# A change to a kernel

A Trainium2 kernel in raw Bass. Each change is traced through the code before it is run; then its result is given, and at the end why.

## The inputs

From the reference program:

~~~python
D_MODEL = 1024
BATCH = 1
SEQ = 512
DEPTH = 2
DEC_BATCH = 8
DEC_SEQ = 1
PAST_LEN = 4096
PAGE_SIZE = 128
N_META = 16
A_HEADS = 4
A_DK = 128
A_DV = 128
A_QK = A_HEADS * A_DK
A_VW = A_HEADS * A_DV
CONV_W = 4
CHUNK = 64
B_HEADS = 8
B_NOPE = 64
B_ROPE = 32
B_DV = 64
Q_RANK = 384
KV_RANK = 256
ROPE_BASE = 10000.0
Q_BLOCK = 128
ATTN_SCALE = (B_NOPE + B_ROPE) ** -0.5
D_FF = 2816
DN_ALPHA = (2 * DEPTH) ** 0.25
DN_BETA = (8 * DEPTH) ** -0.25
LN_EPS = 1e-5
RMS_EPS = 1e-6
IN_SIZES = (Q_RANK, KV_RANK, B_ROPE, 2 * A_QK, A_VW, A_VW, A_HEADS, A_HEADS, D_MODEL, D_MODEL)
N_IN = sum(IN_SIZES)
kernel_name = "hybrid_mlstm_mla_macaron_deepnorm_step"
F32 = jnp.float32
~~~

The reference program's inputs, by name, type and shape:

~~~text
x_prompt: float32 [1, 512, 1024]
x_sample: float32 [8, 1, 1024]
cache_ckv: float32 [2, 320, 128, 256]
cache_krope: float32 [2, 320, 128, 32]
page_table: int32 [8, 32]
state_C: float32 [2, 8, 4, 128, 128]
state_n: float32 [2, 8, 4, 128]
state_m: float32 [2, 8, 4]
state_conv: float32 [2, 8, 3, 1024]
meta: float32 [16, 1024]
w_in: float32 [2, 1024, 4776]
b_in: float32 [2, 4776]
conv_w: float32 [2, 4, 1024]
conv_b: float32 [2, 1024]
mh_g: float32 [2, 512]
q_norm_g: float32 [2, 384]
kv_norm_g: float32 [2, 256]
w_uq: float32 [2, 384, 8, 96]
w_uk: float32 [2, 256, 8, 64]
w_uv: float32 [2, 256, 8, 64]
w_pa: float32 [2, 512, 1024]
w_pb: float32 [2, 512, 1024]
w_o: float32 [2, 1024, 1024]
ffn1_up: float32 [2, 1024, 5632]
ffn1_down: float32 [2, 2816, 1024]
ffn2_up: float32 [2, 1024, 5632]
ffn2_down: float32 [2, 2816, 1024]
ln_g: float32 [2, 3, 1024]
ln_b: float32 [2, 3, 1024]
~~~

## The kernel

This version passes the check below. Parts that the changes do not touch are left out, as marked.

~~~python
from contextlib import ExitStack
import numpy as np
import concourse.bass as bass
from concourse import mybir
F32 = mybir.dt.float32
F32R = mybir.dt.float32r
BF16 = mybir.dt.bfloat16
I32 = mybir.dt.int32
ALU = mybir.AluOpType
ACT = mybir.ActivationFunctionType
AX = mybir.AxisListType
P = 128
D_MODEL, SEQ, DEPTH, DEC, PAST, PAGE = 1024, 512, 2, 8, 4096, 128
N_META, HA, DK, CONV_W = 16, 4, 128, 4
# ... lines 15 to 21 left out
NP_TOK = N_META + SEQ
TOK = NP_TOK + DEC
# ... lines 24 to 26 left out
CH = 88
NCH = NP_TOK // CH
# ... lines 29 to 50 left out
X_TILES = 2 * KT
SUMS = X_TILES + 2
# ... lines 53 to 74 left out
        before, start = self.base, self.n
# ... lines 76 to 80 left out
def hybrid_decoder_program(nc, A, O):
    ctx = ExitStack()
    with ctx:
        BASE = 16512
        cursor = [BASE]
        def place(name, shape, dt, at=None):
            size = int(np.prod(shape[1:])) * (2 if dt == BF16 else 4)
            size = (size + 31) // 32 * 32
            if at is None:
                at = cursor[0]
                cursor[0] += size
                assert cursor[0] <= 229344, (name, cursor[0])
            return nc.alloc_sbuf_tensor_at(name, shape, dt, offset=at)
# ... lines 94 to 101 left out
        AUX = cursor[0]
        res = place("res", [P, KT, TOK], F32)
        TMP = cursor[0]
        tmp = place("tmp", [P, 2, TOK], F32)
        REG = cursor[0]
        h = place("h", [P, FT, TOK], F32)
        H_HI = cursor[0]
        h_hi = place("h_hi", [P, FT, TOK], F32R)
        REG_END = cursor[0]
        h_lo = place("h_lo", [P, FT, TOK], F32R, REG)
        t_raw = place("t_raw", [P, 4, 4, HT], F32, REG + 14 * TOK * 4)
        T_AT = H_HI + 5344
        t_hi = place("t_hi", [P, 4, 4, HT], F32R, T_AT)
        t_lo = place("t_lo", [P, 4, 4, HT], F32R, T_AT + 16 * HT * 4)
        outs = place("outs", [P, 7, HT], F32, T_AT + 32 * HT * 4)
        assert T_AT + 39 * HT * 4 <= REG_END
        q_sums = place("q_sums", [P, 2, 3, 512], F32, AUX + 1024)
        q_first = place("q_first", [P, 3, 512], F32, REG + 8 * TOK * 4)
        RST = cursor[0]
        rstd = place("rstd", [P, TOK], F32)
        ident = place("ident", [P, P], F32)
        ones = place("ones", [P, P], F32)
        cos_t = place("cos_t", [QK_DIM, TOK], F32)
        sin_t = place("sin_t", [QK_DIM, TOK], F32)
        prm = place("prm", [P, R_END], F32)
        misc_b = place("misc_b", [QK_DIM, 1], F32)
        eps_ln = place("eps_ln", [P, 1], F32)
        eps_rms = place("eps_rms", [P, 1], F32)
        rot_m = place("rot_m", [QK_DIM, QK_DIM], F32)
        ident_b = place("ident_b", [CH, CH], BF16)
        mask_b = place("mask_b", [CH, CH], BF16)
        group_sel = place("group_sel", [P, 32], F32)
        page_rows = place("page_rows", [P, 4 * DEC], I32)
        page_base = place("page_base", [P, 4 * DEC], F32)
        page_sub = place("page_sub", [P, 4 * DEC], F32)
        xt = place("xt", [CH, NCH + 1, D_MODEL], F32, REG)
        yt = place("yt", [CH, NCH + 1, D_MODEL], F32, REG)
        ident_r = place("ident_r", [DEC, DEC], F32R)
        zero_b = place("zero_b", [32, HT], BF16)
        log_dk = place("log_dk", [P, 1], F32)
        x_bias = place("x_bias", [P, KT + 4], F32)
        prm_rows = place("prm_rows", [R_LNG, P], F32, AUX)
# ... lines 144 to 149 stand in the diff
        unit_o = place("unit_o", [P, DEC, 2, KV_RANK], F32, AUX)
        kv_rows = place("kv_rows", [CH, NCH, KV_RANK + ROPE], F32, AUX)
        t = [TMP]
        def small(name, shape, dt=F32):
            size = (int(np.prod(shape[1:])) * 4 + 31) // 32 * 32
            t[0] += size
            assert t[0] <= REG, name
            return place(name, shape, dt, t[0] - size)
        new_rows = small("new_rows", [DEC, KV_RANK + ROPE])
        p_t = small("p_t", [P, 4, P])
        q_cur = small("q_cur", [P, 2, 32])
        qz_cur = small("qz_cur", [P, 4, 32])
        unit_nm = small("unit_nm", [P, DEC, 2])
        unit_l = small("unit_l", [P, DEC, 2])
        t[0] = TMP
        m0 = small("m0", [HA, DEC])
        m_prev = small("m_prev", [HA, NCH])
        m_last = small("m_last", [HA, 1 + DEC])
        smp_bc = small("smp_bc", [P, HA, 3, DEC])
        k_w = small("k_w", [P, HA, DEC])
        n_bh = small("n_bh", [P, DEC, HA])
        n_st = n_bh[:, :, :].rearrange("p b h -> p h b")
        n_in = small("n_in", [DEC * HA, P])
        n_rows = small("n_rows", [DEC * HA, P])
        q_n = small("q_n", [P, HA, DEC])
        np_rows = small("np_rows", [HA, P])
        conv_t = small("conv_t", [P, 2 * HA, DEC])
        conv_s = small("conv_s", [P, 2 * HA, DEC])
        s_den = small("s_den", [P, HA, DEC])
        def at(off):
            assert REG + off <= REG_END
            return REG + off
        T4 = TOK * 4
        cq = place("cq", [P, 3, TOK], F32, at(0))
        ckv = place("ckv", [P, 2, TOK], F32, at(3 * T4))
        misc = place("misc", [QK_DIM, TOK], F32, at(5 * T4))
        og = place("og", [P, HA, TOK], F32, at(6 * T4))
        qk = place("qk", [P, 2 * HA, TOK], F32, at(10 * T4))
        v_tok = place("v_tok", [CH, NCH, HA, DK + 2], F32, at(18 * T4))
        o1 = 18 * T4 + NCH * HA * (DK + 2) * 4
        v_smp = place("v_smp", [DEC, HA, DK], F32, at(o1))
# ... lines 191 to 214 left out
        conv_acc = place("conv_acc", [P, 2, NP_TOK], F32, at(o1 - 8192))
# ... lines 216 to 237 left out
        prob = mla("prob", [CH, 2, NP_TOK])
        o_tok = place("o_tok", [CH, NCH, 2, DV], F32, at(m[0] - 2 * NP_TOK * 4))
# ... lines 240 to 254 left out
        uk = place("uk", [P, 2, HB * NOPE], F32, AUX + 8192)
# ... lines 256 to 270 left out
        ps = ctx.enter_context(nc.psum_tensor("ps", [P, 8, 512], F32))
# ... lines 272 to 297 left out
        x_loaded = [sem(f"x_loaded{part}") for part in "ab"]
# ... lines 299 to 303 left out
        affined, xl_made = sems("affined xl_made")
        st_loaded, convst_turned, convst_read, pre_zeroed = sems("st_loaded convst_turned convst_read pre_zeroed")
# ... lines 306 to 335 left out
        def _(sp):
# ... lines 337 to 345 left out
            sp.dma_start(ident[:], A["ident"]).then_inc(x_loaded[0], 16)
            for part, loaded in enumerate(x_loaded):
                cols = slice(part * D_MODEL // 2, (part + 1) * D_MODEL // 2)
# ... lines 349 to 387 left out
            with sp.Fori(0, DEPTH) as l:
# ... lines 389 to 416 left out
                sp.wait_ge(xl_made, (l * 3 + 2) * X_TILES)
# ... lines 418 to 470 left out
                    sp.dma_start(O["y_prompt"][0, 0:CH - N_META], yt[N_META:CH, 0, :]).then_inc(out_stored, 16)
                elif c < NCH:
                    sp.dma_start(O["y_prompt"][0, c * CH - N_META:(c + 1) * CH - N_META], yt[:, c, :]).then_inc(out_stored, 16)
                else:
                    sp.dma_start(O["y_sample"][:, 0, :], yt[0:DEC, c, :]).then_inc(out_stored, 16)
            sp.wait_ge(out_stored, 16 * (NCH + 1))
            for s in range(4):
                sp.wait_ge(c_stored[s], 16 * 2 * DEPTH)
            sp.wait_ge(st_stored, 16 * 8 * DEPTH)
            sp.wait_ge(kv_stored, 16 * 4 * DEPTH)
        @block.gpsimd
        def _(pool):
            nc.gpsimd.memset(eps_ln[:, :], LN_EPS)
            nc.gpsimd.memset(eps_rms[:, :], RMS_EPS)
            nc.gpsimd.memset(misc_b[:, :], 0.0)
            nc.gpsimd.memset(zero_b[:, :], 0.0)
            nc.gpsimd.memset(log_dk[:, :], float(-0.5 * np.log(DK)))
            nc.gpsimd.memset(ident_b[:, :], 1.0)
            nc.gpsimd.memset(mask_b[:, :], 0.0).then_inc(pool_step, 1)
            pool.wait_ge(pool_step, 1)
            nc.gpsimd.affine_select(out=ident_b[:, :], in_=ident_b[:, :], compare_op=ALU.is_equal, fill=0.0,
                                    base=0, pattern=[[-1, CH]], channel_multiplier=1)
            nc.gpsimd.affine_select(out=mask_b[:, :], in_=mask_b[:, :], compare_op=ALU.is_ge, fill=MASK,
                                    base=0, pattern=[[1, CH]], channel_multiplier=-1).then_inc(const_made, 1)
            nc.gpsimd.dma_start(page_rows[:, :], A["page_of"]).then_inc(idx_loaded, 16)
            nc.gpsimd.dma_start(page_sub[:, :], A["page_sub"]).then_inc(idx_loaded, 16)
            pool.wait_ge(idx_loaded, 32)
            nc.gpsimd.tensor_copy(page_base[:, :], page_rows[:, :]).then_inc(pool_step, 1)
            pool.wait_ge(pool_step, 2)
            nc.gpsimd.tensor_scalar(page_base[:, :], page_base[:, :], 16.0, None, ALU.mult).then_inc(pool_step, 1)
            pool.wait_ge(pool_step, 3)
            nc.gpsimd.tensor_tensor(page_base[:, :], page_base[:, :], page_sub[:, :], ALU.add).then_inc(pool_step, 1)
            pool.wait_ge(pool_step, 4)
            ckv_pages = A["cache_ckv"].rearrange("l n (s t) r -> (l n s) (t r)", s=16)
            kr_pages = A["cache_krope"].rearrange("l n (s t) r -> (l n s) (t r)", s=16)
            with pool.Fori(0, DEPTH) as l:
                nc.gpsimd.tensor_copy(page_rows[:, :], page_base[:, :]).then_inc(idx_made, 1)
                pool.wait_ge(idx_made, l + 1)
# ... lines 509 to 515 stand in the diff
                pool.wait_ge(rms_lo, l * 5 + 5)
                pool.sem_inc(waited, 1)
                nc.gpsimd.memset(q_lat[:, :, :, :], 0.0)
                nc.gpsimd.memset(q_z[:, :, :, :], 0.0)
                nc.gpsimd.memset(v_c[:, :, :, DV:DV + 1], 1.0)
                nc.gpsimd.memset(v_c[:, :, :, DV + 1:DV + 2], 0.0).then_inc(q_zeroed, 1)
                pool.wait_ge(kv_read, l * 7 + 7)
                pool.sem_inc(waited, 1)
                one = bass.ds(l, 1)
                nc.gpsimd.dma_start(uk[:, :, :], A["w_uk"][one].rearrange("o (k p) h d -> p (o k) (h d)", p=P)).then_inc(ukv_loaded, 16)
                def load_unit(u):
                    for half in range(2):
                        for dst, src, n in zip(page_buffer(u % PAGE_BUFFERS), (ckv_pages, kr_pages), (8 * KV_RANK, 8 * ROPE)):
                            nc.gpsimd.indirect_dma_start(dst[:, half * n:(half + 1) * n], None, src,
                                                         bass.IndirectOffsetOnAxis(ap=page_rows[:, 2 * u + half:2 * u + half + 1], axis=0)
                                                         ).then_inc(pg_loaded[u % PAGE_BUFFERS], 16)
                pool.wait_ge(w_used, l * B_ALL + B_MRG + SLOTS)
                pool.sem_inc(waited, 1)
                load_unit(0)
                load_unit(1)
                pool.wait_ge(a_olo, l * 4 + 4 + 1)
                pool.sem_inc(waited, 1)
                load_unit(2)
                load_unit(3)
                for u in range(PAGE_BUFFERS, 2 * DEC):
                    pool.wait_ge(u_out, l * 4 * DEC + 2 * (u - PAGE_BUFFERS) + 2 + 4)
                    pool.sem_inc(waited, 1)
                    load_unit(u)
                pool.wait_ge(u_out, l * 4 * DEC + 2 * (2 * DEC - 1) + 4)
                pool.sem_inc(waited, 1)
                nc.gpsimd.dma_start(uv[:, :, :], A["w_uv"][one].rearrange("o (k p) h d -> p (o k) (h d)", p=P)).then_inc(ukv_loaded, 16)
                pool.wait_ge(u_out, l * 4 * DEC + 4 * DEC + 4)
                pool.sem_inc(waited, 1)
        @block.tensor
        def _(pe):
            mm, turn = nc.tensor.matmul, nc.tensor.transpose
            THREE = ((w_hi, 0), (w_hi, 1), (w_lo, 0))
            def ready(l, k, i=0, per=0):
                pe.wait_ge(lo_made, l * B_ALL + k + i * per + 1 + SLOTS)
            def product(p, k, tiles, m, x, first, last, k0=0, off=0, x_all=None, made=xl_made):
                s = k % SLOTS
                for t_ in range(tiles):
                    if x_all is not None:
                        pe.wait_ge(made, x_all - (KT - 1) + t_)
                    for n, (w, part) in enumerate(THREE):
                        for half in range(2):
                            ins = mm(ps[0:m, 2 * p + half, 0:HT], w[:, s, off + t_ * m:off + t_ * m + m],
                                     x[part][:, k0 + t_, half * HT:(half + 1) * HT],
# ... lines 564 to 568 left out
            for kt in range(KT):
                pe.wait_ge(x_loaded[kt // 4], 64 if kt // 4 else 80)
                if kt >= 4:
                    pe.wait_ge(xl_made, KT + kt - 3)
                col = (kt % 4) * 1024 + 72
                for c in range(NCH + 1):
                    n = CH if c < NCH else DEC
                    ins = turn(psf[:, col + c * CH:col + c * CH + n], xt[0:n, c, kt * P:(kt + 1) * P], ident[0:n, 0:n])
# ... lines 577 to 584 left out
            def mean(m, hf):
                pe.wait_ge(summed, m * 3 + hf + 2)
                for part in range(2):
                    ins = mm(ps[:, 4 + hf, 0:HT], ones[:, :], tmp[:, part, half(hf)], start=part == 0, stop=part == 1)
# ... lines 589 to 598 left out
            def piece(bank, k, tiles, x, hf, first, last, k0=0):
                for t_ in tiles:
                    for n, (w, part) in enumerate(THREE):
                        ins = mm(ps[:, bank, 0:HT], w[:, k % SLOTS, t_ * P:(t_ + 1) * P], x[part][:, k0 + t_, half(hf)],
                                 start=first and t_ == tiles[0] and n == 0, stop=last and t_ == tiles[-1] and n == 2)
                return ins
            def skewed(l, m, tiles):
                made = (m + 1) * X_TILES
                for hf in range(2):
# ... lines 608 to 610 left out
                    for kt in range(KT):
                        pe.wait_ge(xl_made, made + hf * KT + kt + 1)
# ... lines 613 to 631 left out
            def strassen(l, f, k_up):
                ff = l * 2 + f
                def group(r, bank, xs, k0, cols, i, par, first, opened=True):
# ... lines 635 to 638 left out
                    for kt in range(4):
                        for n, (w, part) in enumerate(THREE):
                            ins = mm(ps[:, bank, 0:HT], half_slot(w, r)[:, kt * P:(kt + 1) * P], xs[part][:, k0 + kt, cols],
# ... lines 642 to 676 left out
            def ffn(l, f, k_up, k_dn, x_needed):
# ... lines 678 to 687 left out
                def two_tiles(i):
                    for c, n in enumerate(DOWN_TILES):
                        for nt in range(2):
                            ready(l, k_dn + 12 * i + 2 * c + nt)
                        for t_ in range(n):
                            if i == 0:
                                pe.wait_ge(hl_made, l * 44 + f * FT + 8 * c + t_ + 1 + 2)
                            for nt in range(2):
                                s = (k_dn + 2 * c + nt) % SLOTS
                                for m_, (w, part) in enumerate(THREE):
                                    for hf in range(2):
                                        ins = mm(ps[:, 2 * nt + hf, 0:HT], w[:, s, t_ * P:(t_ + 1) * P], HH[part][:, 8 * c + t_, half(hf)],
# ... lines 700 to 702 left out
                        if i == c == 0:
                            pe.wait_ge(up_joined, (ff + 1) * UP_JOINED)
                            if f == 0:
                                pe.wait_ge(prm_loaded, (l + 1) * 13 * 16)
                                turn(ps[:, 6, 0:R_LNG], prm_rows[:, :], ident[0:R_LNG, 0:R_LNG])
                                turn(ps[:, 6, R_LNG:R_END], prm_rows2[:, :], ident[0:R_END - R_LNG, 0:R_END - R_LNG]).then_inc(prm_turned, 1)
# ... lines 709 to 745 left out
                    keep_warm(0, 20)
            def turn_kv(l, c):
                n = CH if c < NCH else DEC
                sl = slice(c * CH, c * CH + n)
                b = 4 + c % 4
                if c >= 4:
                    pe.wait_ge(kv_read, l * 7 + c - 3)
                for r in range(2):
                    turn(ps[0:n, b, r * P:(r + 1) * P], ckv[:, r, sl], ident[:, :])
                turn(ps[0:n, b, KV_RANK:KV_RANK + ROPE], misc[64:96, sl], ident[64:96, 64:96]).then_inc(kv_turned, 1)
            def mlstm(l):
                pe.wait_ge(proj_read, l * PROJ + 18 + 4)
                for c in range(NCH + 1):
                    n = CH if c < NCH else DEC
                    for h in range(HA):
                        ins = turn(ps[0:n, c, h * P:(h + 1) * P], v_fm[:, h, c * CH:c * CH + n], ident[:, :])
                    ins.then_inc(turned, 1)
                for g in range(2):
                    if g == 1:
                        pe.wait_ge(turned_read, l * 9 + 1)
                    for i in range(4):
                        ins = turn(ps[0:3 + DEC, (7 + g) % 8, i * P:(i + 1) * P], pre[:, 4 * g + i, NP_TOK:NP_TOK + 3 + DEC], ident[:, :])
                    ins.then_inc(turned, 1)
                def gate_part(t_, half, first, last):
                    k = B_QK + 3 * HA + t_
                    if first == 0:
                        if half == 0:
                            ready(l, k)
                        pe.wait_ge(proj_read, l * PROJ + 18 + 2 * t_ + half + 4)
                    for kt in range(first, last):
                        for n, (w, part) in enumerate(THREE):
                            ins = mm(ps[:, 3, 0:HT], w[:, k % SLOTS, kt * P:(kt + 1) * P], XX[part][:, kt, half * HT:(half + 1) * HT],
                                     start=kt == 0 and n == 0, stop=kt == KT - 1 and n == 2)
                    if last == KT:
                        ins.then_inc(w_used if half else tile_made, 1)
                pe.wait_ge(turned_read, l * 9 + 4)
                gate_part(0, 0, 0, KT)
                pe.wait_ge(conv_silu, l * 9 + 9)
                pe.wait_ge(gate_exp, l * 3 + 3)
# ... lines 785 to 793 stand in the diff
                    for h in range(HA):
                        ins = turn(ps[0:CH, 6, h * P:(h + 1) * P], qk[:, HA + h, sl], ident[:, :])
                    ins.then_inc(ch_in, 1)
                    if c:
                        pe.wait_ge(ch_we, (l * NCH + c) * 2)
# ... lines 799 to 805 stand in the diff
                chunk_in(0)
                gate_part(0, 1, 0, KT)
                for c in range(NCH):
                    sm_c, wk_c = (s_m, s_m2)[c % 2], (w_k, w_k2)[c % 2]
                    pe.wait_ge(ch_own, l * NCH + c + 1)
                    pe.wait_ge(ch_we, (l * NCH + c) * 2 + 1)
                    chunk_we(c, 1)
                    if c + 1 < NCH:
                        chunk_in(c + 1)
                    gate_part(1 + c // 2, c % 2, 0, KT)
                    if c:
                        pe.wait_ge(ch_done, l * NCH + c)
                    mm(ps[:, 5, 0:HA * CH], ones[0:CH, :], sm_c[:, :, :], start=True, stop=False, skip_group_check=True)
                    for h in range(HA):
                        mm(state_bank(h), wk_c[:, h, :], v_tok[:, c, h, :], start=True, stop=True, skip_group_check=True)
                    for h in range(HA):
                        mm(ps[:, 4, h * CH:(h + 1) * CH], v_tok[:, c, h, 0:DK], sm_c[:, h, :], start=True, stop=False, skip_group_check=True)
                        if h == 0:
                            pe.wait_ge(ch_mix, l * NCH + c + 1)
                        mm(ps[:, 4, h * CH:(h + 1) * CH], c_st[:, h, 0:DK], q_w[:, h, :], start=False, stop=True, skip_group_check=True)
# ... lines 826 to 834 stand in the diff
                mm(ps[:, 2, 0:HA * DEC], ones[:, :], q_n[:, :, :], start=True, stop=True).then_inc(n_den, 1)
                turn(ps[0:DEC * HA, 3, 0:P], n_bh[:, :, :], ident[:, :]).then_inc(n_den, 1)
                for b in range(DEC + 1):
                    if b < DEC:
                        if b >= 2:
                            pe.wait_ge(c_new, l * DEC + b - 1)
                        row_b = ident_r[:, b:b + 1].to_broadcast([DEC, P])
                        mm(ps[:, 5 + b % 2, :], row_b, v_hi[:, :, :], start=True, stop=False)
                        mm(ps[:, 5 + b % 2, :], row_b, v_lo[:, :, :], start=False, stop=True).then_inc(c_vb, 1)
                        keep_warm(1, 12, 256)
                    if b:
                        pe.wait_ge(c_new, l * DEC + b)
                        for h in range(HA):
                            ins = mm(ps[:, 7, h * DEC + b - 1:h * DEC + b], c_smp[:, (b - 1) % 4, h, :], qk[:, h, NP_TOK + b - 1:NP_TOK + b], start=True, stop=True)
                        ins.then_inc(c_read, 1)
                pe.wait_ge(smp_h, l + 1)
                pe.wait_ge(n_rows_made, l * 2 + 2)
                for h in range(HA):
                    if h >= 2:
                        pe.wait_ge(hn_cent, l * HA + h - 1)
                    for half in range(2):
                        ins = mm(ps[:, 2 * (h % 2) + half, 0:HT], ones[:, :], qk[:, h, half * HT:(half + 1) * HT], start=True, stop=True)
                    ins.then_inc(hn_mean, 1)
                for h in range(HA):
                    pe.wait_ge(hn_sq, l * HA + h + 1)
                    if h >= 2:
                        pe.wait_ge(hn_std, l * HA + h - 1)
                    for half in range(2):
                        ins = mm(ps[:, 4 + 2 * (h % 2) + half, 0:HT], ones[:, :], sq_h[:, h, half * HT:(half + 1) * HT], start=True, stop=True)
                    ins.then_inc(hn_var, 1)
            def mla_prompt(l):
                pe.wait_ge(hal_made, l * HA + HA)
                for i in range(5):
                    pe.wait_ge(rms_sq, l * 5 + i + 1)
                    for half in range(2):
                        ins = mm(ps[:, 2 * (i // 3) + half, 0:HT], ones[:, :], sq_h[:, i % 4, half * HT:(half + 1) * HT], start=i in (0, 3), stop=i in (2, 4))
                    ins.then_inc(rms_sum, 1)
                for half in range(2):
                    ins = mm(ps[0:QK_DIM, 4 + half, 0:HT], rot_m[:, :], misc[:, half * HT:(half + 1) * HT], start=True, stop=True)
# ... lines 874 to 883 left out
                def turn_out(n):
                    pe.wait_ge(a_norm, n)
                    for q in range(NCH):
                        col = 4 * 512 + 72 + q * CH
                        ins = turn(psf[:, col:col + CH], o_tok[:, q, :, :], ident[0:CH, 0:CH])
                    ins.then_inc(a_turned, 1)
                def head_pair(i, first):
# ... lines 891 to 927 left out
                    def turn_probs(n):
# ... lines 929 to 934 left out
                        for kt in range(q + 1):
                            ins = turn(psf[0:CH, col + kt * CH:col + (kt + 1) * CH], prob[:, n % 2, kt * CH:(kt + 1) * CH], ident[0:CH, 0:CH])
# ... lines 937 to 952 left out
                    for c in range(NCH):
                        ins = turn(ps[0:CH, 6 + c // 4, (c % 4) * P:(c % 4 + 1) * P], v_p[:, c * CH:(c + 1) * CH], ident[:, :])
# ... lines 955 to 968 left out
            def mla_samples(l):
# ... lines 970 to 972 left out
                for h in range(HB):
                    for r in range(2):
                        ins = turn(ps[0:NOPE, h // 2, (h % 2) * KV_RANK + r * P:(h % 2) * KV_RANK + (r + 1) * P], uk[:, r, h * NOPE:(h + 1) * NOPE], ident[:, :])
# ... lines 976 to 982 left out
                def turn_q(l, i, h2, q, b):
# ... lines 984 to 986 left out
                    for r in range(2):
                        for j in range(4):
                            o = (4 * q + j) * KV_RANK + r * P
                            ins = turn(ps[:, 2 * (q % 2) + r, j * P:(j + 1) * P], page_buffer(b)[0][:, o:o + P], ident[:, :])
# ... lines 991 to 1007 left out
                def turn_p(n):
                    pe.wait_ge(u_exp, n + 1 + 1)
                    pe.wait_ge(u_tread, n + 1)
                    for q in range(4):
                        ins = turn(ps[:, 7, q * P:(q + 1) * P], prob_u[:, q, :], ident[:, :])
# ... lines 1013 to 1023 left out
                def sequence(l, i, round_, s_, first):
                    for h2 in range(2):
# ... lines 1026 to 1029 left out
                        for half in range(2):
                            if before or half:
                                pe.wait_ge(kr_read, n * 2 + half)
                            for q in (2 * half, 2 * half + 1):
                                ins = turn(ps[:, 4, q * P:(q + 1) * P], page_buffer(b)[1][:, q * P:(q + 1) * P], ident[:, :])
# ... lines 1035 to 1057 left out
                for b in range(DEC):
                    for r in range(2):
                        mm(ps[0:32, 6, b:b + 1], q_lat[:, r, b, :], ckv[:, r, NP_TOK + b:NP_TOK + b + 1], start=r == 0, stop=False)
                    ins = mm(ps[0:32, 6, b:b + 1], q_z[0:QK_DIM, b, 2, :], misc[:, NP_TOK + b:NP_TOK + b + 1], start=False, stop=True)
                ins.then_inc(j_score, 1)
                for part in range(2):
                    turn(ps[0:DEC, 7, part * P:(part + 1) * P], unit_nm[:, :, part], ident[:, :])
                    turn(ps[0:DEC, 7, (2 + part) * P:(3 + part) * P], unit_l[:, :, part], ident[:, :])
                pe.wait_ge(j_sread, l + 1)
                pe.sem_inc(waited, 1)
                turn(ps[0:DEC, 6, 64:96], j_sn[:, :], ident[0:32, 0:32]).then_inc(j_turned, 1)
# ... lines 1069 to 1075 left out
                for part in range(2):
                    ins = turn(ps[:, 4, part * DEC:(part + 1) * DEC], j_m[:, part, :], ident[0:DEC, 0:DEC])
# ... lines 1078 to 1081 left out
                for g in range(2):
                    cols = slice(g * KV_RANK, (g + 1) * KV_RANK)
                    mm(ps[:, 5, cols], j_new[:, 4 * g:4 * g + 4, :], new_rows[:, 0:KV_RANK], start=True, stop=False, skip_group_check=True)
                    for part in range(2):
                        for j in range(4):
                            ins = mm(ps[32 * j:32 * j + 32, 5, cols], j_sel[:, 4 * g + j, part, :], unit_o[:, 4 * g + j, part, :],
                                     start=False, stop=part == 1, skip_group_check=True)
# ... lines 1089 to 1091 left out
                for r in range(2):
                    for g in range(2):
                        ins = turn(ps[:, 4, (2 * r + g) * P:(2 * r + g + 1) * P], j_rows[:, g, r, :], ident[:, :])
# ... lines 1095 to 1104 left out
            with pe.Fori(0, DEPTH) as l:
                ffn(l, 0, B_UP1, B_DN1, l * 3 * X_TILES + X_TILES)
                skewed(l, l * 3, [[(B_IN, 0, KT)], [(B_IN + 1, 0, KT)], [(B_IN + 2, 0, 4), (B_IN + 3, 4, 4)]])
                for tile, parts in enumerate((((0, 0, 8, P),), ((1, 0, 8, P),), ((2, 0, 4, P), (3, 4, 4, P)), ((4, 0, 8, P),), ((5, 0, 8, P),),
# ... lines 1109 to 1111 left out
                    if tile == 3:
                        pe.wait_ge(st_loaded, (l + 1) * 48)
                        pe.sem_inc(waited, 1)
                        for i in range(2 * HA):
                            ins = turn(ps[:, 7, i * 24:(i + 1) * 24], conv_in[:, i * P:(i + 1) * P], ident[0:24, 0:24])
# ... lines 1117 to 1161 left out
            for chunks in (range(4), range(4, NCH + 1)):
                for kt in range(KT):
                    pe.wait_ge(affined, KT + DEPTH * 3 * X_TILES + kt + 1)
                    for c in chunks:
# ... lines 1166 to 1168 left out
                        ins = turn(ps[0:n, 2 * (c % 4) + kt // 4, (kt % 4) * P:(kt % 4 + 1) * P], res[:, kt, c * CH:c * CH + n], ident[:, :])
# ... lines 1170 to 1172 left out
        def _(act):
# ... lines 1174 to 1188 left out
            for kt in range(KT):
                col = (kt % 4) * 1024 + 72
                act.wait_ge(tile_made, kt + 1)
                if kt == 0:
                    f(ident_r[:, :], ident[0:DEC, 0:DEC], ACT.Copy)
# ... lines 1194 to 1196 left out
            def norm(l, k, refill):
# ... lines 1198 to 1200 left out
                def squares(hf):
                    for nt in range(KT):
                        act.wait_ge(centered, m * X_TILES + hf * KT + nt + 1)
# ... lines 1204 to 1211 left out
                def rounded(hf, tiles):
                    for nt in tiles:
                        act.wait_ge(normed, m * X_TILES + hf * KT + nt + 1)
# ... lines 1215 to 1290 left out
                f(outs[:, O_M1, :], ps[:, 4, 0:HT], ACT.Copy).then_inc(up_read, 1)
                upper(1)
                group_done(Q2, i, 1)
                down_hi(0)
                group_done(Q1, i, 1)
                down_hi(1)
                upper(2)
                upper(3)
                group_done(A12, i, 1)
                f(outs[:, O_G1, :], ps[:, 4, 0:HT], ACT.Silu).then_inc(up_read, 1)
                for t_ in range(4, 8):
                    upper(t_)
                group_done(A22, i, 1)
                down_hi(2)
                act.wait_ge(up_joined, ff * UP_JOINED + p * 7 + 2 + S_C12)
                f(outs[:, O_C12, :], outs[:, O_C12, :], ACT.Silu).then_inc(up_read, 1)
                group_done(Q4, i, 1)
                down_hi(3)
                for t_ in range(8, FT):
                    upper(t_)
                if f_ == 0:
                    act.wait_ge(prm_turned, l + 1)
                    f(prm[:, :], ps[:, 6, 0:R_END], ACT.Copy).then_inc(prm_ready, 1)
                tables(EXP_LN)
                for j in range(3 * (KT - 1)):
                    hi(l, k_dn + j + 4)
                norm(l, 2 * f_, k_dn + 3 * KT)
            def conv_out_silu(l, i):
                act.wait_ge(conv_done, l * 9 + i + 1)
                f(qk[:, i, 0:NP_TOK], conv_acc[:, i % 2, :], ACT.Silu, bias=prm[:, R_CONVB + i:R_CONVB + i + 1]).then_inc(conv_silu, 1)
            def in_projection(l):
                for tile, (blocks, dst, bias) in enumerate((
                        ((0,), cq[:, 0, :], prm[:, 0:1]), ((1,), cq[:, 1, :], prm[:, 1:2]), ((2, 3), cq[:, 2, :], prm[:, 2:3]),
                        ((4,), ckv[:, 0, :], prm[:, 3:4]), ((5,), ckv[:, 1, :], prm[:, 4:5]), ((6, 7), misc[:, :], misc_b[:, :]))):
                    for k in blocks:
                        hi(l, B_IN + k + 4)
                    used(l, B_IN + blocks[-1])
                    f(two(dst), pair(tile % 4, QK_DIM if tile == 5 else P), ACT.Identity, bias=bias).then_inc(proj_read, 1)
                    if tile == 2:
# ... lines 1330 to 1335 stand in the diff
                f(row_we[:, 0, :], row_we[:, 0, :], ACT.Ln, bias=ones[0:HA, 0:1]).then_inc(gate_f, 1)
                act.wait_ge(pre_zeroed, l + 1)
                for t_ in range(3 * HA):
                    if t_ == 3:
                        tables(SILU)
                    hi(l, B_QK + t_ + 4)
                    used(l, B_QK + t_)
                    bias = prm[:, R_QK + t_:R_QK + t_ + 1]
                    dst = two(pre[:, t_, 3:3 + TOK]) if t_ < 8 else two(v_fm[:, t_ % 4, :])
                    f(dst, pair((6 + t_) % 4), ACT.Identity, bias=bias).then_inc(proj_read, 1)
                    if 3 <= t_ < 11:
                        conv_out_silu(l, t_ - 3)
                act.wait_ge(conv_done, l * 9 + 9)
                f(qk[:, :, NP_TOK:TOK], conv_s[:, :, :], ACT.Silu).then_inc(conv_silu, 1)
                tables(EXP_LN)
            def mlstm(l):
                act.wait_ge(gate_rows, l + 1)
                f(row_we[:, 0, :], row_we[:, 0, :], ACT.Exp).then_inc(gate_exp, 1)
                f(row_we[:, 1, :], row_we[:, 1, :], ACT.Exp, scale=-1.0).then_inc(gate_exp, 1)
                f(row_a[:, NP_TOK:TOK], row_a[:, NP_TOK:TOK], ACT.Exp, bias=log_dk[0:HA, 0:1]).then_inc(gate_exp, 1)
                for c in range(NCH + 1):
                    act.wait_ge(turned, l * 9 + c + 1)
                    n = CH if c < NCH else DEC
                    src = ps[0:n, c, :].rearrange("p (h d) -> p h d", h=HA)
                    if c == NCH:
                        f(v_hi[:, :, :], src, ACT.Copy)
                    f(v_tok[:, c, :, 0:DK] if c < NCH else v_smp[:, :, :], src, ACT.Copy).then_inc(turned_read, 1)
                for g in range(2):
                    act.wait_ge(turned, l * 9 + 8 + g)
                    f(conv_out[:, g * 512:(g + 1) * 512], ps[0:3 + DEC, (7 + g) % 8, :], ACT.Copy).then_inc(turned_read, 1)
                def gate_out(t_, half):
                    if half:
                        used(l, B_QK + 3 * HA + t_)
                    else:
                        act.wait_ge(tile_made, KT + l * HALF_TILES + 1 + t_ + 1)
                    f(og[:, t_, half * HT:(half + 1) * HT], ps[:, 3, 0:HT], ACT.Identity,
                      bias=prm[:, R_QK + 3 * HA + t_:R_QK + 3 * HA + t_ + 1]).then_inc(proj_read, 1)
                def chunk_weights(c, part):
                    act.wait_ge(ch_in, (l * NCH + c) * 4 + 3 + part)
                    we = (we_bc, we_bc2)[c % 2]
                    f(we[:, :, part, :], ps[:, 2, 0:HA * CH].rearrange("p (h t) -> p h t", h=HA), ACT.Copy).then_inc(ch_we, 1)
# ... lines 1377 to 1419 left out
            def mla_prompt(l):
# ... lines 1421 to 1442 left out
                def upper_out(i):
                    act.wait_ge(a_turned, l * 52 + i * 13 + 13)
                    col = 4 * 512 + 72
                    dst = ob_hi[:, i:i + 1, 0:NP_TOK] if isinstance(i, int) else ob_hi[:, bass.ds(i, 1), 0:NP_TOK]
                    f(dst.rearrange("p o t -> p (o t)"), psf[:, col:col + NP_TOK], ACT.Copy).then_inc(a_oread, 1)
# ... lines 1448 to 1479 left out
            def mla_samples(l):
# ... lines 1481 to 1549 left out
                f(ob_hi[:, :, NP_TOK:TOK], ps[:, 5, 0:4 * DEC].rearrange("p (i b) -> p i b", b=DEC), ACT.Copy).then_inc(j_oread, 1)
# ... lines 1551 to 1573 left out
            for nt in range(KT):
                act.wait_ge(xl_made, DEPTH * 3 * X_TILES + KT + nt + 1)
# ... lines 1576 to 1581 left out
        def _(dve):
# ... lines 1583 to 1590 left out
            for s_, n in ((lo_made, SLOTS), (res_done, 2), (hl_made, 2), (pg_read_v, 2), (a_tread, 1), (a_olo, 1), (g_mul, 2), (xl_made, KT)):
                dve.sem_inc(s_, n)
            for kt in range(KT):
                col = (kt % 4) * 1024 + 72
                dve.wait_ge(affined, kt + 1)
                v.tensor_tensor(x_lo[:, kt, :], psf[:, col:col + TOK], x_hi[:, kt, :].bitcast(F32), ALU.subtract).then_inc(xl_made, 1)
# ... lines 1597 to 1599 left out
            dve.wait_ge(xl_made, 2 * KT)
# ... lines 1601 to 1619 left out
            def norm(l, k, tiles, scale, refill):
# ... lines 1621 to 1645 left out
                def scaled(hf, first, last):
                    for nt in range(first, last + 1):
# ... lines 1648 to 1651 left out
                        if nt > first:
                            dve.wait_ge(affined, KT + m * X_TILES + hf * KT + nt)
                            b = R_LNB + 8 * k + nt - 1
                            v.scalar_tensor_tensor(x_lo[:, nt - 1, half(hf)], res[:, nt - 1, half(hf)], prm[:, b:b + 1],
                                                   x_hi[:, nt - 1, half(hf)].bitcast(F32), ALU.add, ALU.subtract).then_inc(xl_made, 1)
# ... lines 1657 to 1663 left out
                dve.wait_ge(centered, m * X_TILES + KT)
# ... lines 1665 to 1677 left out
                dve.wait_ge(centered, m * X_TILES + 2 * KT)
                scaled(1, 0, KT)
                if k:
                    dve.wait_ge(normed, m * X_TILES + 2 * KT)
# ... lines 1682 to 1839 left out
            def gate_scans(l):
                ig = misc[0:HA, :]
                p_, lf, big = row_p[:, :], row_we[:, 0, :], row_we[:, 1, :]
                pr, sm = slice(0, NP_TOK), slice(NP_TOK, TOK)
# ... lines 1844 to 1849 left out
                for c in range(NCH):
                    sl = slice(c * CH, (c + 1) * CH)
                    step(v.tensor_tensor_scan(p_[:, sl], ones[0:HA, 0:CH], lf[:, sl], 0.0, ALU.mult, ALU.add))
                step.wait()
                v.tensor_tensor(row_a[:, pr], ig[:, pr], p_[:, pr], ALU.subtract)
                v.tensor_tensor(row_a[:, sm], ig[:, sm], big[:, sm], ALU.subtract)
                v.memset(m_prev[:, 0:1], 0.0)
                v.tensor_copy(m_prev[:, 1:NCH], big[:, CH - 1:(NCH - 1) * CH:CH])
                v.tensor_copy(m_last[:, 0:1], big[:, NP_TOK - 1:NP_TOK])
                step(v.tensor_copy(m_last[:, 1:1 + DEC], big[:, sm]))
                step.then(v.tensor_tensor(p_[:, pr], p_[:, pr], big[:, pr], ALU.subtract))
                v.tensor_tensor(lf[:, pr].rearrange("p (c t) -> p c t", c=NCH), p_[:, pr].rearrange("p (c t) -> p c t", c=NCH),
                                m_prev[:, :].unsqueeze(2).to_broadcast([HA, NCH, CH]), ALU.add)
                v.tensor_tensor(lf[:, sm], p_[:, sm], big[:, sm], ALU.subtract).then_inc(gate_rows, 1)
            def conv(l, i):
# ... lines 1865 to 1869 left out
                step.then(v.tensor_scalar(acc, pre[:, i, 0:NP_TOK], taps[0], None, ALU.mult))
                for j in range(1, CONV_W):
                    ins = v.scalar_tensor_tensor(acc, pre[:, i, j:j + NP_TOK], taps[j], acc, ALU.mult, ALU.add)
# ... lines 1873 to 1875 left out
            def conv_samples(l):
                dve.wait_ge(convst_read, l + 1)
                step.then(v.tensor_copy(win[:, :, :, 3], pre[:, :, 3 + NP_TOK:3 + TOK]))
                def tap(j):
                    return prm[:, R_CONVW + 8 * j:R_CONVW + 8 * j + 8].unsqueeze(2).to_broadcast([P, 2 * HA, DEC])
# ... lines 1881 to 1884 left out
                bias = prm[:, R_CONVB:R_CONVB + 8].unsqueeze(2).to_broadcast([P, 2 * HA, DEC])
                v.tensor_tensor(conv_s[:, :, :], conv_s[:, :, :], bias, ALU.add).then_inc(conv_done, 1)
            def mlstm(l):
# ... lines 1888 to 1890 left out
                def own(c):
# ... lines 1892 to 1895 left out
                    v.tensor_tensor(wk_c[:, :, :], ps[0:CH, 6, :].rearrange("p (h d) -> p h d", h=HA),
                                    dec_m[:, :, CH - 1:CH].to_broadcast([CH, HA, DK]), ALU.mult).then_inc(ch_own, 1)
                own(0)
                for c in range(NCH):
                    sl = slice(c * CH, (c + 1) * CH)
                    we = (we_bc, we_bc2)[c % 2]
                    dve.wait_ge(ch_we, (l * NCH + c) * 2 + 1)
                    step.then(v.tensor_tensor(q_w[:, :, :], qk[:, 0:HA, sl], we[:, :, 0, :], ALU.mult))
                    v.tensor_tensor(q_wn[:, :, :], q_w[:, :, :], c_st[:, :, DK:DK + 1].to_broadcast([P, HA, CH]), ALU.mult).then_inc(ch_mix, 1)
# ... lines 1905 to 1907 left out
                    step(v.tensor_tensor(c_st[:, :, :], c_st[:, :, :], we[:, :, 0, CH - 1:CH].to_broadcast([P, HA, DK + 2]), ALU.mult))
# ... lines 1909 to 1917 left out
                    v.tensor_tensor(qk[:, 0:HA, sl], ps[:, 4, 0:HA * CH].rearrange("p (h t) -> p h t", h=HA), r_den[:, :, :], ALU.mult).then_inc(ch_done, 1)
                sm = slice(NP_TOK, TOK)
# ... lines 1920 to 1924 left out
                for b in range(DEC):
                    dve.wait_ge(c_loaded[b % 4], (l * 2 + b // 4 + 1) * 16)
                    c_ = c_smp[:, b % 4, :, :]
                    step(v.tensor_tensor(c_, c_, smp_bc[:, :, 0, b:b + 1].to_broadcast([P, HA, DK]), ALU.mult))
                    dve.wait_ge(c_vb, l * DEC + b + 1)
                    step.then(v.tensor_tensor(c_add[:, :, :], ps[:, 5 + b % 2, :].rearrange("p (h d) -> p h d", h=HA),
                                              k_w[:, :, b:b + 1].to_broadcast([P, HA, DK]), ALU.mult))
# ... lines 1932 to 1950 left out
            def mla_prompt(l):
# ... lines 1952 to 1972 left out
                def lower_out(i):
                    dve.wait_ge(a_oread, l * 4 + i + 1)
                    one = slice(i, i + 1) if isinstance(i, int) else bass.ds(i, 1)
                    o_hi, o_lo = [o[:, one, 0:NP_TOK].rearrange("p o t -> p (o t)") for o in (ob_hi, ob_lo)]
                    col = 4 * 512 + 72
                    v.tensor_tensor(o_lo, psf[:, col:col + NP_TOK], o_hi.bitcast(F32), ALU.subtract).then_inc(a_olo, 1)
                def head_pair(i, first, last=False):
                    at48, at52 = l * 48 + i * 12, l * 52 + i * 13
                    for j in range(2):
# ... lines 1982 to 1988 left out
                        v.tensor_copy(q_smp[:, bass.ds(i * 2 + j, 1), :].rearrange("p o b -> p (o b)"), q_[:, NP_TOK:TOK]).then_inc(q_roped, 1)
# ... lines 1990 to 2011 left out
                    v.tensor_tensor(o_tok[:, :, :, :].rearrange("p q h e -> p h q e"), out[:, :, :, 0:DV],
                                    att_r[:, :, :].unsqueeze(3).to_broadcast([CH, 2, NCH, DV]), ALU.mult).then_inc(a_norm, 1)
# ... lines 2014 to 2020 left out
            def mla_samples(l):
# ... lines 2022 to 2029 left out
                def sequence(i):
                    one = bass.ds(i, 1)
                    v.tensor_copy(q_cur[:, :, :].unsqueeze(2), q_lat[:, :, one, :])
                    v.tensor_copy(qz_cur[:, :, :].unsqueeze(1), q_z[:, one, :, :]).then_inc(q_copied, 1)
# ... lines 2034 to 2049 left out
                top = j_top[:, :].unsqueeze(1).unsqueeze(1).to_broadcast([DEC, 2, 4, 32])
# ... lines 2051 to 2059 left out
                part = j_t[:, :].unsqueeze(1).unsqueeze(1).to_broadcast([DEC, 2, 4, 32])
                v.tensor_tensor(groups(j_m[:, 0:2, :]), groups(j_m[:, 0:2, :]), part, ALU.mult)
                step.then(v.tensor_tensor(j_m[:, 2, 0:32], j_m[:, 2, 0:32], j_t[:, :], ALU.mult))
                v.tensor_tensor(j_new[:, :, :], ident[0:DEC, 0:DEC].unsqueeze(2).to_broadcast([DEC, DEC, 32]),
                                j_m[:, 2:3, 0:32].to_broadcast([DEC, DEC, 32]), ALU.mult).then_inc(j_weights, 1)
                lo(l, B_MRG + 2)
                dve.wait_ge(j_tread, l * 3 + 3)
                for a in range(2):
                    ins = v.tensor_tensor(j_sel[:, :, a, :], group_sel[:, :].unsqueeze(1).to_broadcast([P, DEC, 32]),
                                          j_w[:, a, :].unsqueeze(2).to_broadcast([P, DEC, 32]), ALU.mult)
# ... lines 2070 to 2072 left out
                v.tensor_tensor(ob_lo[:, :, NP_TOK:TOK], ps[:, 5, 0:4 * DEC].rearrange("p (i b) -> p i b", b=DEC),
                                ob_hi[:, :, NP_TOK:TOK].bitcast(F32), ALU.subtract).then_inc(j_lo, 1)
            with dve.Fori(0, DEPTH) as l:
# ... lines 2076 to 2079 left out
                for t_ in range(3 * HA):
                    lo(l, B_QK + t_ + 4)
                    if t_ == 1:
                        gate_scans(l)
                        dve.wait_ge(pre_zeroed, l + 1)
# ... lines 2085 to 2116 left out
_OUTS = [("y_prompt", (1, SEQ, D_MODEL)), ("y_sample", (DEC, 1, D_MODEL)),
         ("new_ckv_prompt", (DEPTH, 1, NP_TOK, KV_RANK)), ("new_krope_prompt", (DEPTH, 1, NP_TOK, ROPE)),
# ... lines 2119 to 2123 left out
def shape_constants():
    half = ROPE // 2
    pos = np.concatenate([np.arange(NP_TOK), np.full(DEC, PAST)]).astype(np.float32)
# ... lines 2127 to 2137 left out
    return {"ident": np.eye(P, dtype=np.float32), "ones": np.ones((P, P), np.float32), "cos": cos, "sin": sin,
# ... lines 2139 to 2143 left out
    data = {name: np.ascontiguousarray(inputs[name]) for name in _INS}
# ... lines 2145 to 2156 left out
~~~

## The check

Each version is built for the chip and then run in the instruction-level simulator with its race detector on. The run must end, and the outputs must be finite and agree with the reference within bounds. A version can fail by a data race, a semaphore race, a deadlock, NaN or inf, wrong values, a read of memory that it has not written, or a refusal by the build. The simulator fills memory that was never written with NaN and refuses most reads of bytes that still belong to an earlier tile.

## Change 1, to the kernel above

~~~diff
--- before.py
+++ after.py
@@ -144,6 +144,7 @@
         prm_rows2 = place("prm_rows2", [R_END - R_LNG, P], F32, AUX + 512)
         conv_in = place("conv_in", [DEC * 3, 2 * HA * DK], F32, AUX)
         conv_out = place("conv_out", [3 + DEC, 2 * HA * DK], F32, AUX + 4096)
+        rows_all = place("rows_all", [P, 4, TOK], F32, AUX + 8320)
         row_a = place("row_a", [HA, TOK], F32, AUX + 8320)
         row_p = place("row_p", [HA, TOK], F32, AUX + 8320 + 2144)
         row_we = place("row_we", [HA, 2, TOK], F32, AUX + 8320 + 4288)
@@ -509,7 +510,9 @@
                 pool.sem_inc(waited, 1)
                 nc.gpsimd.tensor_scalar(page_base[:, :], page_base[:, :], float(16 * N_POOL), None, ALU.add)
                 pool.wait_ge(w_used, l * B_ALL + B_IN + 4)
+                pool.wait_ge(xl_made, (l * 3 + 2) * X_TILES)
                 pool.sem_inc(waited, 1)
+                nc.gpsimd.memset(rows_all[:, :, :], 0.0)
                 nc.gpsimd.memset(pre[:, :, 0:3], 0.0)
                 nc.gpsimd.memset(v_tok[:, :, :, DK:DK + 1], 1.0)
                 nc.gpsimd.memset(v_tok[:, :, :, DK + 1:DK + 2], 0.0).then_inc(pre_zeroed, 1)
@@ -785,9 +788,9 @@
                 pe.wait_ge(turned_read, l * 9 + 9)
                 def chunk_in(c):
                     sl = slice(c * CH, (c + 1) * CH)
-                    mm(ps[0:CH, 0, 0:HA * CH], row_a[:, sl], ident[0:HA, 0:HA].unsqueeze(2).to_broadcast([HA, HA, CH]), start=True, stop=False)
+                    mm(ps[0:CH, 0, 0:HA * CH], rows_all[:, 0, sl], ident[:, 0:HA].unsqueeze(2).to_broadcast([P, HA, CH]), start=True, stop=False)
                     for h in range(HA):
-                        mm(ps[0:CH, 0, h * CH:(h + 1) * CH], ident[0:HA, h:h + 1].to_broadcast([HA, CH]), row_p[:, sl], start=False, stop=False)
+                        mm(ps[0:CH, 0, h * CH:(h + 1) * CH], ident[:, h:h + 1].to_broadcast([P, CH]), rows_all[:, 1, sl], start=False, stop=False)
                     mm(ps[0:CH, 0, 0:HA * CH], ident_b[:, :], mask_b[:, :].unsqueeze(1).to_broadcast([CH, HA, CH]), start=False, stop=True).then_inc(ch_in, 1)
                     for h in range(HA):
                         mm(ps[0:CH, 1, h * CH:(h + 1) * CH], qk[:, HA + h, sl], qk[:, h, sl], start=True, stop=True)
@@ -799,7 +802,7 @@
                     chunk_we(c, 0)
                 def chunk_we(c, part):
                     for h in range(HA):
-                        ins = mm(ps[:, 2, h * CH:(h + 1) * CH], ident[0:HA, h:h + 1].to_broadcast([HA, P]), row_we[:, part, c * CH:(c + 1) * CH], start=True, stop=True)
+                        ins = mm(ps[:, 2, h * CH:(h + 1) * CH], ident[:, h:h + 1].to_broadcast([P, P]), rows_all[:, 2 + part, c * CH:(c + 1) * CH], start=True, stop=True)
                     ins.then_inc(ch_in, 1)
                 def state_bank(h):
                     return ps[:, 7, h * (DK + 2):(h + 1) * (DK + 2)] if h < HA - 1 else ps[:, 4, HA * CH:HA * CH + DK + 2]
@@ -826,9 +829,9 @@
                     mm(ps[:, 5, 0:HA * CH], ones[:, :], q_wn[:, :, :], start=False, stop=True, skip_group_check=True).then_inc(ch_out, 1)
                 pe.wait_ge(ch_done, l * NCH + NCH)
                 for h in range(HA):
-                    one_h = ident[0:HA, h:h + 1].to_broadcast([HA, P])
-                    mm(ps[:, 0, h * 24:h * 24 + 16], one_h, row_we[:, :, NP_TOK:TOK], start=True, stop=True)
-                    mm(ps[:, 0, h * 24 + 16:h * 24 + 24], one_h, row_a[:, NP_TOK:TOK], start=True, stop=True)
+                    one_h = ident[:, h:h + 1].to_broadcast([P, P])
+                    mm(ps[:, 0, h * 24:h * 24 + 16], one_h, rows_all[:, 2:4, NP_TOK:TOK], start=True, stop=True)
+                    mm(ps[:, 0, h * 24 + 16:h * 24 + 24], one_h, rows_all[:, 0, NP_TOK:TOK], start=True, stop=True)
                 turn(ps[:, 1, 0:DEC * HA], n_in[:, :], ident[0:DEC * HA, 0:DEC * HA])
                 turn(ps[0:HA, 4, 0:P], c_st[:, :, DK], ident[:, :]).then_inc(smp_bc_made, 1)
                 pe.wait_ge(n_made, l + 1)
@@ -1330,6 +1333,7 @@
                         act.wait_ge(convst_turned, l + 1)
                         f(win[:, :, :, 0:3], ps[:, 7, 0:192].rearrange("p (c b j) -> p c b j", c=2 * HA, j=3), ACT.Copy).then_inc(convst_read, 1)
                 act.wait_ge(proj_read, l * PROJ + 6 + 4)
+                act.wait_ge(pre_zeroed, l + 1)
                 f(row_p[:, :], misc[32:32 + HA, :], ACT.Copy).then_inc(gate_f, 1)
                 step.then(f(row_we[:, 0, :], misc[32:32 + HA, :], ACT.Abs))
                 step.then(f(row_we[:, 0, :], row_we[:, 0, :], ACT.Exp, scale=-1.0))
~~~

### Trace

1. Hunks in order.
 - `rows_all` is placed at AUX + 8320 with shape [P, 4, TOK], over `row_a`, `row_p` and `row_we`.
 - Pool gains a wait on `xl_made` and a memset of `rows_all` before the `pre` memset.
 - `chunk_in`: the five row matmuls into bank 0 contract over 128 partitions, using `rows_all[:, 0]` and `rows_all[:, 1]`.
 - `chunk_we`: bank 2, using `rows_all[:, 2 + part]`.
 - Sample broadcast: bank 0, using `rows_all[:, 2:4]` and `rows_all[:, 0]`.
 - ACT gains `wait_ge(pre_zeroed, l + 1)` before the copy into `row_p`.

2. Addresses. TOK = 16 + 512 + 8 = 536, so one fp32 row is 2144 bytes. `rows_all` takes 4 * 2144 = 8576 bytes, AUX + 8320 to AUX + 16896. Slot 0 is at 8320 (`row_a`), slot 1 at 8320 + 2144 (`row_p`), and slots 2 and 3 at 8320 + 4288 (`row_we[:, 0]` and `row_we[:, 1]`). Each old name maps to the new index used in its place: `row_a` to 0, `row_p` to 1, `row_we[:, part]` to 2 + part. The cursor does not move, because `at` is given. The bytes are already claimed by `res`, which starts at AUX and is 8 * 2144 = 17152 bytes long, so there is no space question.

3. What else shares those bytes in partitions 4 to 127? `conv_in` is 4096 bytes at AUX and `conv_out` runs from 4096 to 8192, both below 8320. `kv_rows` is 6 * 288 * 4 = 6912 bytes at AUX, also below. `prm_rows` and `prm_rows2` end by AUX + 1024. The real overlaps are `res`, `q_sums` (1024 to 13312), `uk` (8192 to 12288) and `unit_o` (0 to 16384). Each needs an order against the new memset. Places in lines 191 to 214 and 216 to 237 are not printed, but any tensor placed here starts at partition 0, so it would also cover the bytes of the four old rows.

4. `res` against the memset. Does the Pool wait come late enough? DVE raises `xl_made` by KT = 8 at the start, then 8 more for the initial `x_lo`, giving 16. Each norm adds X_TILES = 16. The first norm of layer 0 ends at 32, and the wait is (0 * 3 + 2) * 16 = 32. For layer 1 there are three norms in layer 0 and one in layer 1: 16 + 4 * 16 = 80, and the wait is (3 + 2) * 16 = 80. So it needs the last `x_lo` of that norm, whose instruction reads `res[:, nt - 1, half(hf)]` and carries the increment. That instruction follows a wait on `affined`, so the ACT work on the same tile precedes it. The SP queue guards its own step with the same number, `sp.wait_ge(xl_made, (l * 3 + 2) * X_TILES)`. `res` has had its last read.

5. Is `res` needed later, now that 124 more partitions are zeroed? Partitions 0 to 3 of the same bytes are overwritten by the gate rows in every layer, and `res` is used uniformly over partitions. A live residual would therefore have lost four partitions already. The only effect of the memset on timing is that it comes earlier than the row writes. A `res` access in that gap would have to be in unprinted lines; the printed ones go through `x_hi` and `x_lo`.

6. `q_sums`, `uk` and `unit_o`. `q_sums` belongs to the feed-forward block; the norm after it raises `xl_made`, so its use is over. `uk` in the same layer is loaded by Pool only after `kv_read` l * 7 + 7, later in Pool's program. Are the row readers on PE done by then? PE executes `mlstm` before `turn_kv` reads and `mla_prompt`; Pool also waits on `rms_lo` l * 5 + 5, whose sums start after `mlstm`. The widened reads sit at the same program points as the old reads. The layer 0 uses of `uk` and `unit_o` precede the layer 1 norm that brings 80.

7. Do writers of the rows come after the memset? Pool runs the `rows_all` memset, three further memsets, and the last raises `pre_zeroed`. The Trainium skill's GPSIMD page says an instruction completes only when all eight cores are done, and each core begins the next instruction after its share of the previous one. Completion of the last memset therefore covers all four. No new memset is read by a Pool instruction, so that page's warning on cross-core reads is not met. ACT then runs `act.wait_ge(pre_zeroed, l + 1)` before `f(row_p...)`, and the `row_we` Abs, Exp and Ln follow. Layer 0 waits for 1 and layer 1 for 2, with one increment per layer.

8. DVE writes `row_a`, `row_p` and `row_we[:, 1]` in `gate_scans`, which is called before `dve.wait_ge(pre_zeroed, l + 1)`. Could `row_a` be written before the zeroing and then lost? The scan takes `lf = row_we[:, 0, :]`, the output of the ACT Ln that raises `gate_f`. That Ln now follows the `pre_zeroed` wait. The wait in lines 1844 to 1849 is not printed, but the input dependence and the purpose of `gate_f` put the writes behind it.

9. PE reads partitions 4 to 127 written by Pool. Before `chunk_in(0)` PE has `pe.wait_ge(gate_exp, l * 3 + 3)`. Those three increments are on ACT instructions after its `pre_zeroed` wait, so the chain Pool, ACT, PE is complete. The samples' read of `rows_all[:, 0, NP_TOK:TOK]` follows the third Exp, which writes exactly those columns. All four slots in the other partitions hold 0.0 over all 536 columns, so no NaN enters.

10. Deadlock. Pool waits on `w_used` l * B_ALL + B_IN + 4, met by the PE blocks before `B_IN`. The new ACT wait stands after six projection evacuations (`proj_read` l * PROJ + 6 + 4), and the old identical wait stood right after the Ln. Between them are only ACT operations on `misc`, `row_p` and `row_we`, and Pool depends on none of them. `xl_made` has reached its number before the second-half projection blocks finish. In layer 1 Pool must first leave layer 0 through `u_out`, which PE and ACT pass earlier as well. No cycle appears.

11. Operands and values. In `chunk_in(0)` the stationary operand is [128, 88] and the moving one [128, 4, 88], 352 columns into bank 0. For each h, the stationary [128, 88] is column h of `ident`, and the moving one is [128, 88]. At c = 5 the slice is 440 to 528, inside the row. In `chunk_we`, [128, 128] meets [128, 88]. For samples `rows_all[:, 2:4, 528:536]` has 16 columns, then 8: h * 24 + 24 tops at 96. Every pair has K = 128 at partition 0, fp32 on both sides. `ident[:, h]` is 1 only at partition h < 4, and `ident[:, 0:HA]` is zero from partition 4 on, so the added terms are 0 * 0. Start and stop flags are as before, and the bf16 mask matmul still closes the bank 0 group.

12. Weighing. No fault followed from the printed lines. The riskiest new access is the full-partition memset over the bytes of `res`; it is closed before by `pool.wait_ge(xl_made, (l * 3 + 2) * X_TILES)` and after by `act.wait_ge(pre_zeroed, l + 1)`. What remains is an unprinted DVE wait or an unprinted AUX user between norm and gates. The forecast is that this version passes.

Verdict before the run: it passes the check (chance of passing: 88 in 100).

### Result

The version read memory that it had not written, or went out of bounds.

~~~text
RuntimeError: Attempt to read data for sbuf tensor rows_all_92 (id: 49) accessed memory that's potentially conflicting with
  - row_a_93 (line 93, 
~~~

## Trying a fix

The message says that a read through `rows_all_92` touched bytes potentially conflicting with `row_a_93`; it is cut after "(line 93,". Both are separate `place` results at AUX + 8320. Pool zeroes the range through `rows_all`, then DVE writes partitions 0 to 3 through `row_a`, so those bytes belong to the other tensor when `chunk_in` reads `rows_all[:, 0, sl]`. The added `rows_all` placement, read in place of the old names, set this off; no semaphore can cure it. Every accessor must share one tensor. `row_p` at +2144 and `row_we` at +4288 carry the same slip for `rows_all[:, 1]` and `rows_all[:, 2:4]`, used in `chunk_in`, `chunk_we` and the sample broadcast. Turning the three definitions into views mends all writers at once, including any in left-out lines.

~~~diff
--- before.py
+++ after.py
@@ -146,7 +146,7 @@
         conv_out = place("conv_out", [3 + DEC, 2 * HA * DK], F32, AUX + 4096)
         rows_all = place("rows_all", [P, 4, TOK], F32, AUX + 8320)
-        row_a = place("row_a", [HA, TOK], F32, AUX + 8320)
-        row_p = place("row_p", [HA, TOK], F32, AUX + 8320 + 2144)
-        row_we = place("row_we", [HA, 2, TOK], F32, AUX + 8320 + 4288)
+        row_a = rows_all[0:HA, 0, :]
+        row_p = rows_all[0:HA, 1, :]
+        row_we = rows_all[0:HA, 2:4, :]
         unit_o = place("unit_o", [P, DEC, 2, KV_RANK], F32, AUX)
         kv_rows = place("kv_rows", [CH, NCH, KV_RANK + ROPE], F32, AUX)
~~~

The gate rows are now written and read through `rows_all`, so no older name owns their bytes. Offsets remain 0, 2144 and 4288, shapes remain [4, 536] and [4, 2, 536], and no count or space total changes. The new risk is slicing a view again with an integer, as in `row_we[:, 0, :]`; `p_[:, sl]` already slices a view. A race of the wide memset with an unprinted AUX user could also have been hidden. A pass is likely. Chance of passing: 86 in 100.

The patched version passed the check.

The run confirms that slices of one tensor satisfy the check; the patched version was not run on a chip. Addresses, data and order are as before, so the patch only quiets the check. It gives up nothing of the change, and no other place needs mending. "Every accessor must share one tensor" is too wide: `res` and `uk` overlap these bytes and stay separate. "Including any in left-out lines" holds for writers that use the three redefined names; whether the left-out lines write these rows in another way cannot be read from the printed code.

## Why change 1 failed

The stated check decides the case: most reads of bytes that still belong to an earlier tile are refused, and this one was. Before the change PE read `row_a[:, sl]`, the name under which the bytes were written. A chip has only addresses, and the order runs `pre_zeroed`, row writes, `gate_exp`, PE reads; for the DVE writes it likely rests on an unprinted wait. On the printed code only the checker objects.

The trace in hindsight. Step 2 had the fault in hand and passed it. It noted "Each old name maps to the new index used in its place" and took equal addresses as enough, without asking under which name the bytes are written before `rows_all` is read. Step 9 then closed with "the chain Pool, ACT, PE is complete", which settles order but not ownership. Step 11 checked values and start partitions and had the same gap. Step 12 then said that no fault followed from the printed lines, which is false; it left only unprinted lines as a risk. The patched version changes none of the waits or addresses that these steps examined, only the tensor behind the names.

Step 6 also states as fact that PE runs `mlstm` before the `turn_kv` reads, though the calls that fix this order are not printed. Nothing in the result turns on that. The byte ranges in steps 2 and 3 and the `xl_made` counts 32 and 80 in step 4 recount correctly.

To carry over. When a change adds a tensor over bytes that existing tensors already occupy, check for each read through the new name whether the last write went through that same tensor. Equal addresses and complete semaphores do not satisfy this simulator; slices of one tensor do.
